# A change to a kernel

A Trainium2 kernel in Tile. Each change is traced through the code before it is run; then its result is given, and at the end why.

## The inputs

From the reference program:

~~~python
D_MODEL = 1024
BATCH = 1
SEQ = 256
DEPTH = 1
D_A = D_MODEL
K_A = 3
D_B = D_MODEL
K_B = 31
N_MEM = 256
N_HEADS = 4
HEAD_DIM = D_MODEL // N_HEADS
D_ATT = N_HEADS * HEAD_DIM
N_BRANCH = 3
D_FF = 2816
K_F = 3
EPS = 1e-6
IN_SPLITS = (3 * D_A, 3 * D_A + 2 * D_B, 3 * D_A + 2 * D_B + D_ATT)
D_IN = 3 * D_A + 2 * D_B + D_ATT + N_BRANCH * D_MODEL
DEPTH_2 = 2
GRID_W = 64
HEAD_DIM_2 = 64
Q_BLOCK = 128
ROPE_THETA = 10000.0
A_HEADS = 8
A_KV_HEADS = 2
B_HEADS = 8
B_Q_RANK = 384
B_KV_RANK = 256
B_NOPE = 64
B_ROPE = 32
B_V = 64
C_HEADS = 16
C_WIN_ROWS = 8
C_WIN_COLS = 16
D_FF_2 = 4 * D_MODEL
A_Q = A_HEADS * HEAD_DIM_2
A_KV = A_KV_HEADS * HEAD_DIM_2
EVEN_SPLITS = (A_Q, A_Q + A_KV, A_Q + 2 * A_KV, A_Q + 2 * A_KV + B_Q_RANK,
               A_Q + 2 * A_KV + B_Q_RANK + B_KV_RANK)
EVEN_IN = A_Q + 2 * A_KV + B_Q_RANK + B_KV_RANK + B_ROPE
MIX_WIDTH = A_HEADS * HEAD_DIM_2 + B_HEADS * B_V
C_WIDTH = C_HEADS * HEAD_DIM_2
N_EVEN = (DEPTH_2 + 1) // 2
def setup_inputs(seed=0):
    out = dict(first_inputs(seed))
    for name, value in second_inputs(seed + 1).items():
        if name != "x":
            out[name + "_2"] = value
    return out
def setup_inputs(seed=0):
    import zlib
    import numpy as np
    out = dict(_drawn_inputs(seed))
    spreads = {}
    factors = {'norm_mem_g': 8.0,
     'b_gate': 8.0,
     'conv_b_bias': 3.004,
     'ln_b_g': 6.469,
     'ln_b_b': 6.22,
     'norm_ffn_g': 3.825,
     'norm_mix_2': 3.0,
     'ev_a_q_norm_2': 8.0,
     'ev_a_k_norm_2': 8.0,
     'ev_b_q_norm_2': 8.0,
     'ev_b_kv_norm_2': 8.0,
     'od_rpb_2': 5.035}
    for name, (base, spread) in spreads.items():
        noise = np.random.default_rng([zlib.crc32(name.encode()), seed]).standard_normal(out[name].shape)
        drawn = base * np.exp(spread * noise) if base else spread * noise
        out[name] = __import__('jax').numpy.asarray(drawn.astype(out[name].dtype))
    for name, factor in factors.items():
        out[name] = (out[name] * factor).astype(out[name].dtype)
    return out
~~~

## The kernel

This version passes the check below. Parts that the changes do not touch are left out, as marked.

~~~python
from contextlib import ExitStack
import concourse.bass as bass
import concourse.tile as tile
from concourse import mybir
from concourse._compat import with_exitstack
F32 = mybir.dt.float32
F32R = mybir.dt.float32r
AF = mybir.ActivationFunctionType
ALU = mybir.AluOpType
AX = mybir.AxisListType
PSUM = bass.MemoryType.PSUM
EPS = 1e-6
LOOK = 2
RAW = 3
UNIT = 2048
VEC_PARTS = [
    ("norm_mem_g", 8), ("norm_mix_g", 8), ("conv_b_w", 248), ("conv_b_bias", 8), ("conv_a_w", 24),
    ("b_gate", 24), ("ln_b_g", 8), ("ln_b_b", 8), ("norm_ffn_g", 8), ("conv_ffn_w", 132),
    ("norm_final_g", 8), ("norm_mix_2", 16), ("ev_b_q_norm_2", 3), ("ev_b_kv_norm_2", 2), ("norm_ffn_2", 16),
]
VEC_AT = {}
_n = 0
# ... lines 23 to 25 left out
NVEC = _n
def unit_order():
    o = []
    for i in range(4):
        o.append(("kvk", i))
    for i in range(4):
        o += [("win", 12 + i), ("win", 16 + i)]
    for i in range(4):
        o.append(("win", 20 + i))
    for cb in range(2):
        for kq in range(2):
# ... lines 37 to 47 left out
    for kq in range(2):
        for cb in range(2):
# ... lines 50 to 58 left out
    for kq in range(2):
        for cb in range(2):
# ... lines 61 to 63 left out
    for i in range(4):
        o += [("odqk", i), ("odqk", 4 + i)]
    for kq in range(2):
        for cb in range(2):
            o.append(("odout", cb, kq))
    o += ffn_order(1)
    return o
def ffn_order(l):
    o = [("fup", l, 0), ("fup", l, 1)]
    for u in range(2, 16):
        o += [("fup", l, u), ("fdown", l, (u - 2) % 2, (u - 2) // 2)]
    o += [("fdown", l, 0, 7), ("fdown", l, 1, 7)]
    return o
@with_exitstack
def kernel_body(ctx: ExitStack, tc: tile.TileContext, a: dict, out: bass.AP):
    nc = tc.nc
    pe, act, dve, pool = nc.tensor, nc.scalar, nc.vector, nc.gpsimd
    const = ctx.enter_context(tc.tile_pool(name="const", bufs=1))
    p_raw = ctx.enter_context(tc.tile_pool(name="raw", bufs=RAW))
    p_hi = ctx.enter_context(tc.tile_pool(name="hi", bufs=LOOK + 1))
    p_lo = ctx.enter_context(tc.tile_pool(name="lo", bufs=LOOK + 1))
    p_big = ctx.enter_context(tc.tile_pool(name="big", bufs=11))
    p_scr = ctx.enter_context(tc.tile_pool(name="scr", bufs=10))
    p_sm = ctx.enter_context(tc.tile_pool(name="sm", bufs=8))
    p_ps = ctx.enter_context(tc.tile_pool(name="ps", bufs=8, space=PSUM))
    ctx.enter_context(tc.manual_schedule())
    def big(shape=(128, 8, 256), dt=F32):
        return p_big.tile(list(shape), dt, tag="big", name="big")
    def scr(shape=(128, 2, 256), dt=F32):
        return p_scr.tile(list(shape), dt, tag="scr", name="scr")
    def small(n, name="sm"):
        return p_sm.tile([128, n], F32, tag="sm", name=name)
    def ps(shape=(128, 2, 256)):
        return p_ps.tile(list(shape), F32, tag="ps", name="ps")
    def unit_src(key):
        k = key[0]
        if k in ("kvk", "win", "wa", "wb", "wc", "up", "uq", "odqk"):
            return a[k][key[1]]
        if k in ("kvv", "wo", "down", "evin", "evout", "odv", "odout"):
            return a[k][key[1], key[2]]
        if k == "evin2":
            return a[k][key[1]]
        if k in ("down5", "ukv"):
            return a[k]
        if k == "fup":
            return a["fup"][key[1], key[2]]
        return a["fdown"][key[1], key[2], key[3]]
    order = unit_order()
    st = {"i": 0, "load": 0, "split": 0}
    raws, parts = {}, {}
    def load_to(n):
        while st["load"] < min(n, len(order)):
            i = st["load"]
            src = unit_src(order[i])
            w = src.shape[1]
            t = p_raw.tile([128, UNIT], F32, tag="raw", name="raw")
            if i < 2:
                for c in range(2):
                    nc.sync.dma_start(out=t[:, c * w // 2:(c + 1) * w // 2], in_=src[:, c * w // 2:(c + 1) * w // 2])
            else:
                nc.sync.dma_start(out=t[:, :w], in_=src)
            raws[i] = (t, w)
            st["load"] += 1
    def split_to(n):
        while st["split"] < min(n, len(order)):
            i = st["split"]
            load_to(i + 1)
            t, w = raws.pop(i)
            hi = p_hi.tile([128, UNIT], F32R, tag="hi", name="hi")
            lo = p_lo.tile([128, UNIT], F32R, tag="lo", name="lo")
            cuts = [0, w // 2, w] if i < 2 else [0, w]
            for c0, c1 in zip(cuts, cuts[1:]):
                act.copy(hi[:, c0:c1], t[:, c0:c1])
                dve.tensor_sub(lo[:, c0:c1], t[:, c0:c1], hi[:, c0:c1].bitcast(F32))
            parts[i] = (hi[:, :w], lo[:, :w])
            st["split"] += 1
    bg = []
    def background(n):
        for _ in range(n):
            if not bg:
                return
            bg.pop(0)()
    def pump():
        split_to(st["i"] + LOOK)
        load_to(st["i"] + LOOK + RAW)
    def take(key, ahead=True, work=0):
        i = st["i"]
        assert order[i] == key, (order[i], key)
        if ahead:
            split_to(i + 1 + LOOK)
            load_to(i + 1 + LOOK + RAW)
        else:
            split_to(i + 1)
        st["i"] += 1
        background(work)
        return parts.pop(i)
    def mm3(out_, sh, sl, mh, ml, first, last):
        pe.matmul(out_, lhsT=sh, rhs=mh, start=first, stop=False)
        pe.matmul(out_, lhsT=sh, rhs=ml, start=False, stop=False)
        pe.matmul(out_, lhsT=sl, rhs=mh, start=False, stop=last)
    def a_mm(out_, w, c, xh, xl, k0, k1, K=8):
        wh, wl = (v.rearrange("p (k c) -> p k c", k=K) for v in w)
        for k in range(k0, k1):
            mm3(out_, wh[:, k, c * 128:(c + 1) * 128], wl[:, k, c * 128:(c + 1) * 128],
                xh[:, k, :], xl[:, k, :], k == 0, k == K - 1)
    def a_unit(key, xh, xl, work=0):
        w = take(key, work=work)
        p = ps()
        for c in range(2):
            a_mm(p[:, c, :], w, c, xh, xl, 0, 8)
        return p
    def b_mm(out_, w, K, xh, xl, k0, t, first, last, c0=0, cols=None):
        wh, wl = (v.rearrange("p (k c) -> p k c", k=K) for v in w)
        n = wh.shape[2] if cols is None else cols
        for k in range(K):
            mm3(out_, xh[:, k0 + k, t * 128:(t + 1) * 128], xl[:, k0 + k, t * 128:(t + 1) * 128],
                wh[:, k, c0:c0 + n], wl[:, k, c0:c0 + n], first and k == 0, last and k == K - 1)
    ident = const.tile([128, 128], F32, name="ident")
    flip = const.tile([128, 128], F32, name="flip")
    vecs = const.tile([128, NVEC], F32, name="vecs")
    ones = const.tile([128, 128], F32, name="ones")
    nhalf = const.tile([128, 256], F32, name="nhalf")
    X = const.tile([128, 2, 1024], F32, name="X")
    gfin = const.tile([128, 1024], F32, name="gfin")
    ropeC = const.tile([128, 2, 64], F32, name="ropeC")
    ropeS = const.tile([128, 2, 64], F32, name="ropeS")
    ropeC2 = const.tile([128, 2, 32], F32, name="ropeC2")
    ropeS2 = const.tile([128, 2, 32], F32, name="ropeS2")
    gq = const.tile([128, 64], F32, name="gq")
    gk = const.tile([128, 64], F32, name="gk")
    mask = const.tile([128, 64], F32, name="mask")
    def vec(name, k):
        c = VEC_AT[name] + k
        return vecs[:, c:c + 1]
    memT = big()
    nc.scalar.dma_start(out=vecs[:, 0:16], in_=a["vecs"][:, 0:16])
    nc.sync.dma_start(out=memT[:, 0:4], in_=a["memT"][:, 0:4])
    load_to(1)
    nc.sync.dma_start(out=memT[:, 4:8], in_=a["memT"][:, 4:8])
    load_to(2)
    nc.sync.dma_start(out=X, in_=a["x"].rearrange("(t p) c -> p t c", p=128))
    nc.scalar.dma_start(out=ident, in_=a["ident"])
    nc.scalar.dma_start(out=vecs[:, 16:], in_=a["vecs"][:, 16:])
    dve.memset(ones, 1.0)
    pool.memset(nhalf, -0.5)
    def power(out_, in_):
        n = in_.shape[-1]
        pool.tensor_tensor(out_, in_, nhalf[:, :n], op=ALU.pow)
    def split_g(hi, lo, src, g):
        act.activation(hi, src, AF.Copy, scale=g)
        dve.scalar_tensor_tensor(lo, src, g, hi.bitcast(F32), op0=ALU.mult, op1=ALU.subtract)
    def split(hi, lo, src):
        act.copy(hi, src)
        dve.tensor_sub(lo, src, hi.bitcast(F32))
    def transposes(src, chunks, sink, idn=None):
        for q in range(0, len(chunks), 2):
            p = ps()
            cs = chunks[q:q + 2]
            for c, ch in enumerate(cs):
                for t in range(2):
                    pe.transpose(p[:, c, t * 128:(t + 1) * 128], src(t, ch), ident if idn is None else idn)
            sink(cs, p)
    def new_xT():
        return big(dt=F32R), big(dt=F32R)
    def t_resid(cb, xh, xl, gcol):
        def sink(cs, p):
            for c, ch in enumerate(cs):
                split_g(xh[:, ch, :], xl[:, ch, :], p[:, c, :], gcol(ch))
        transposes(lambda t, ch: X[:, t, ch * 128:(ch + 1) * 128], [cb * 4 + i for i in range(4)], sink)
    def row_scale(r, n=None):
        p = ps((128, 256))
        for t in range(2):
            pe.matmul(p[:, t * 128:(t + 1) * 128], lhsT=r[:, t:t + 1].to_broadcast([128, 128]), rhs=ident, start=True, stop=True)
        return p
    mh, ml = big(dt=F32R), big(dt=F32R)
    for k in range(8):
        split_g(mh[:, k, :], ml[:, k, :], memT[:, k, :], vec("norm_mem_g", k))
        if k == 3:
            split_to(1)
    split_to(2)
    load_to(2 + RAW)
    kT, qT, vM = big(), big(), big()
    kps = [a_unit(("kvk", 0), mh, ml)]
    sq = big()
    act.activation(sq, memT, AF.Square, scale=1.0 / 32)
    sqs = scr((128, 256))
    dve.tensor_reduce(sqs, sq.rearrange("p c t -> p t c"), axis=AX.X, op=ALU.add)
    mean = ps((128, 256))
    kps.append(a_unit(("kvk", 1), mh, ml))
    pe.matmul(mean, lhsT=ones, rhs=sqs, start=True, stop=True)
    Rm = scr((128, 256))
    dve.tensor_scalar(Rm, mean, EPS, None, op0=ALU.add)
    power(Rm, Rm)
    Rm2 = Rm.unsqueeze(1).to_broadcast([128, 2, 256])
    for i in range(2):
        dve.tensor_tensor(kT[:, 2 * i:2 * i + 2, :], kps[i], Rm2, op=ALU.mult)
    p = ps((128, 256))
    for t in range(2):
        pe.transpose(p[:, t * 128:(t + 1) * 128], Rm[:, t * 128:(t + 1) * 128], ident)
    rm = const.tile([128, 2], F32, name="rm")
    dve.tensor_copy(rm, p.rearrange("p (t c) -> p t c", t=2)[:, :, 0])
    ms = small(2)
    jj = big((128, 1024))
    for t in range(2):
        act.activation(jj, X[:, t, :], AF.Square, scale=1.0 / 32, accum_out=ms[:, t:t + 1])
    pool.tensor_scalar(ms, ms, EPS, None, op0=ALU.add)
    rx = small(2)
    power(rx, ms)
    xn = big((128, 2, 1024))
    for t in range(2):
        dve.tensor_scalar(xn[:, t, :], X[:, t, :], rx[:, t:t + 1], None, op0=ALU.mult)
    for i in range(2, 4):
        p = a_unit(("kvk", i), mh, ml)
        dve.tensor_tensor(kT[:, 2 * i:2 * i + 2, :], p, Rm2, op=ALU.mult)
    xh, xl = new_xT()
    def sink_x(cs, p):
        for c, ch in enumerate(cs):
            split_g(xh[:, ch, :], xl[:, ch, :], p[:, c, :], vec("norm_mix_g", ch))
    transposes(lambda t, ch: xn[:, t, ch * 128:(ch + 1) * 128], list(range(8)), sink_x)
    ub, cv = big(), big()
    def tap(ch, k):
        s = 30 - k
        w = vec("conv_b_w", k * 8 + ch)
        if s == 0:
            return lambda: dve.tensor_scalar(cv[:, ch, :], ub[:, ch, :], w, vec("conv_b_bias", ch), op0=ALU.mult, op1=ALU.add)
        return lambda: dve.scalar_tensor_tensor(cv[:, ch, s:], ub[:, ch, :256 - s], w, cv[:, ch, s:], op0=ALU.mult, op1=ALU.add)
    for i in range(4):
        pu = a_unit(("win", 12 + i), xh, xl, work=3)
        pg = a_unit(("win", 16 + i), xh, xl, work=3)
        sg = scr()
        act.activation(sg, pg, AF.Sigmoid)
        dve.tensor_tensor(ub[:, 2 * i:2 * i + 2, :], pu, sg, op=ALU.mult)
        for k in range(30, -1, -1):
            bg.append(tap(2 * i, k))
            bg.append(tap(2 * i + 1, k))
    for i in range(4):
        p = a_unit(("win", 20 + i), xh, xl, work=5)
        act.copy(qT[:, 2 * i:2 * i + 2, :], p)
    vM = vM.rearrange("p a b -> p (a b)").rearrange("p (t c) -> p t c", t=2)
    for cb in range(2):
        pv = [ps((128, 512)) for _ in range(2)]
        for kq in range(2):
            w = take(("kvv", cb, kq), work=5)
            for t in range(2):
                b_mm(pv[t], w, 4, mh, ml, kq * 4, t, kq == 0, kq == 1)
        for t in range(2):
            act.activation(vM[:, t, cb * 512:(cb + 1) * 512], pv[t], AF.Copy, scale=rm[:, t:t + 1])
    oh, ol = new_xT()
    def cross_head(h):
        s = ps()
        for t in range(2):
            for d in range(2):
                pe.matmul(s[:, t, :], lhsT=qT[:, 2 * h + d, t * 128:(t + 1) * 128], rhs=kT[:, 2 * h + d, :], start=d == 0, stop=d == 1)
        mx = small(2)
        dve.tensor_reduce(mx, s, axis=AX.X, op=ALU.max)
        dve.tensor_scalar(mx, mx, -1.0 / 16, None, op0=ALU.mult)
        pr = scr()
        sm = small(2)
        for t in range(2):
            act.activation(pr[:, t, :], s[:, t, :], AF.Exp, bias=mx[:, t:t + 1], scale=1.0 / 16, accum_out=sm[:, t:t + 1])
        dve.reciprocal(sm, sm)
        for t in range(2):
            dve.tensor_scalar(pr[:, t, :], pr[:, t, :], sm[:, t:t + 1], None, op0=ALU.mult)
        yield
        p = ps()
        for t in range(2):
            for m in range(2):
                pe.transpose(p[:, m, t * 128:(t + 1) * 128], pr[:, t, m * 128:(m + 1) * 128], ident)
        pt = scr()
        act.copy(pt, p)
        yield
        o = ps()
        for d in range(2):
            for m in range(2):
                pe.matmul(o[:, d, :], lhsT=vM[:, m, h * 256 + d * 128:h * 256 + (d + 1) * 128], rhs=pt[:, m, :], start=m == 0, stop=m == 1)
        split(oh[:, 2 * h:2 * h + 2, :], ol[:, 2 * h:2 * h + 2, :], o)
        yield
    ah, al = new_xT()
    for i in range(4):
        head = cross_head(i)
        next(head)
        pc = a_unit(("win", 4 + i), xh, xl, work=4)
        gc = scr()
        act.copy(gc, pc)
        next(head)
        pv = a_unit(("win", 8 + i), xh, xl, work=4)
        gv = scr()
        dve.tensor_tensor(gv, pv, gc, op=ALU.mult)
        ca = scr()
        for c in range(2):
            act.activation(ca[:, c, :], gv[:, c, :], AF.Copy, scale=vec("conv_a_w", 16 + 2 * i + c))
        for s in (1, 2):
            for c in range(2):
                dve.scalar_tensor_tensor(ca[:, c, s:], gv[:, c, :256 - s], vec("conv_a_w", (2 - s) * 8 + 2 * i + c), ca[:, c, s:], op0=ALU.mult, op1=ALU.add)
        next(head)
        pb = a_unit(("win", i), xh, xl, work=4)
        gy = scr()
        dve.tensor_tensor(gy, pb, ca, op=ALU.mult)
        split(ah[:, 2 * i:2 * i + 2, :], al[:, 2 * i:2 * i + 2, :], gy)
    merged = big()
    def gate(u, j, dst):
        p = a_unit(("win", u + j), xh, xl, work=6)
        for c in range(2):
            act.activation(dst[:, c, :], p[:, c, :], AF.Sigmoid, bias=vec("b_gate", (u - 24) * 2 + 2 * j + c))
    for i in range(4):
        sg = scr()
        gate(24, i, sg)
        p = a_unit(("wa", i), ah, al, work=6)
        dve.tensor_tensor(merged[:, 2 * i:2 * i + 2, :], p, sg, op=ALU.mult)
    for i in range(4):
        sg = scr()
        gate(32, i, sg)
        p = a_unit(("wc", i), oh, ol, work=6)
        tm = scr()
        dve.tensor_tensor(tm, p, sg, op=ALU.mult)
        pool.tensor_tensor(merged[:, 2 * i:2 * i + 2, :], merged[:, 2 * i:2 * i + 2, :], tm, op=ALU.add)
    background(len(bg))
    ssum = scr((128, 256))
    dve.tensor_reduce(ssum, cv.rearrange("p c t -> p t c"), axis=AX.X, op=ALU.add)
    sgb = big()
    gate(28, 0, sgb[:, 0:2, :])
    mean = ps((128, 256))
    pe.matmul(mean, lhsT=ones, rhs=ssum, start=True, stop=True)
    mu = scr((128, 256))
    act.activation(mu, mean, AF.Copy, scale=1.0 / 1024)
    dve.tensor_tensor(cv, cv, mu.unsqueeze(1).to_broadcast([128, 8, 256]), op=ALU.subtract)
    sq = big()
    act.activation(sq, cv, AF.Square, scale=1.0 / 32)
    sqs = scr((128, 256))
    dve.tensor_reduce(sqs, sq.rearrange("p c t -> p t c"), axis=AX.X, op=ALU.add)
    gate(28, 1, sgb[:, 2:4, :])
    gate(28, 2, sgb[:, 4:6, :])
    var = ps((128, 256))
    pe.matmul(var, lhsT=ones, rhs=sqs, start=True, stop=True)
    Rl = scr((128, 256))
    dve.tensor_scalar(Rl, var, EPS, None, op0=ALU.add)
    power(Rl, Rl)
    gate(28, 3, sgb[:, 6:8, :])
    bh, bl = new_xT()
    for i in range(4):
        c2 = cv[:, 2 * i:2 * i + 2, :]
        dve.tensor_tensor(c2, c2, Rl.unsqueeze(1).to_broadcast([128, 2, 256]), op=ALU.mult)
        for c in range(2):
            act.activation(cv[:, 2 * i + c, :], cv[:, 2 * i + c, :], AF.Silu, scale=vec("ln_b_g", 2 * i + c), bias=vec("ln_b_b", 2 * i + c))
        split(bh[:, 2 * i:2 * i + 2, :], bl[:, 2 * i:2 * i + 2, :], c2)
    yh, yl = new_xT()
    for i in range(4):
        p = a_unit(("wb", i), bh, bl)
        tm = scr()
        dve.tensor_tensor(tm, p, sgb[:, 2 * i:2 * i + 2, :], op=ALU.mult)
        m2 = merged[:, 2 * i:2 * i + 2, :]
        dve.tensor_tensor(m2, m2, tm, op=ALU.add)
        split(yh[:, 2 * i:2 * i + 2, :], yl[:, 2 * i:2 * i + 2, :], m2)
    def accumulators():
        return {(cb, t): ps((128, 512)) for cb in range(2) for t in range(2)}
    def resid(acc, cb, t, ssq, scale=None):
        xs = X[:, t, cb * 512:(cb + 1) * 512]
        if scale is None:
            dve.tensor_tensor(xs, acc[cb, t], xs, op=ALU.add)
        else:
            dve.scalar_tensor_tensor(xs, acc[cb, t], scale[:, t:t + 1], xs, op0=ALU.mult, op1=ALU.add)
        jk = scr((128, 512))
        act.activation(jk, xs, AF.Square, scale=1.0 / 32, accum_out=ssq[:, 2 * t + cb:2 * t + cb + 1])
    def rms(ssq, dst):
        v = ssq.rearrange("p (t c) -> p t c", t=2)
        pool.tensor_tensor(dst, v[:, :, 0], v[:, :, 1], op=ALU.add)
        pool.tensor_scalar(dst, dst, EPS, None, op0=ALU.add)
        power(dst, dst)
    def last_pair(mm0, mm1, acc, ssq, gcol, scale=None, extra=None):
        nh, nl = new_xT()
        for t in range(2):
            mm0(t)
            resid(acc, 0, t, ssq, scale)
        mm1(0)
        resid(acc, 1, 0, ssq, scale)
        t_resid(0, nh, nl, gcol)
        mm1(1)
        resid(acc, 1, 1, ssq, scale)
        return nh, nl
    def out_units(name, xh, xl, acc, kq):
        for cb in range(2):
            w = take((name, cb, kq))
            for t in range(2):
                b_mm(acc[cb, t], w, 4, xh, xl, kq * 4, t, kq == 0, False)
    def out_last(name, xh, xl, acc, ssq, gcol, kq=1, **kw):
        w = {}
        def mm(cb):
            def go(t):
                if t == 0:
                    w[cb] = take((name, cb, kq) if isinstance(name, str) else name + (cb, kq))
                b_mm(acc[cb, t], w[cb], 4, xh, xl, kq * 4, t, False, True)
            return go
        return last_pair(mm(0), mm(1), acc, ssq, gcol, **kw)
    def first_pair(keys, xh, xl, gcol):
        w = [take(k, ahead=False) for k in keys]
        pp = [[ps((128, 256)) for _ in range(2)] for _ in range(2)]
        for u in range(2):
            for c in range(2):
                a_mm(pp[u][c], w[u], c, xh, xl, 0, 4)
        t_resid(1, xh, xl, gcol)
        for u in range(2):
            for c in range(2):
                a_mm(pp[u][c], w[u], c, xh, xl, 4, 8)
        return pp
    acc = accumulators()
    out_units("wo", yh, yl, acc, 0)
    ssq = small(4)
    gcol = lambda ch: vec("norm_ffn_g", ch)
    xh, xl = out_last("wo", yh, yl, acc, ssq, gcol)
    nc.sync.dma_start(out=gfin, in_=a["gfin1"].to_broadcast([128, 1024]))
    first = first_pair([("up", 0), ("up", 11)], xh, xl, gcol)
    r1 = small(2)
    rms(ssq, r1)
    pR = row_scale(r1)
    R1 = const.tile([128, 256], F32, name="R1")
    act.copy(R1, pR)
    pump()
    def up_post(j, zg, zu, gh, gl):
        zs = []
        for z in (zg, zu):
            s = scr()
            if isinstance(z, list):
                for c in range(2):
                    dve.tensor_tensor(s[:, c, :], z[c], R1, op=ALU.mult)
            else:
                dve.tensor_tensor(s, z, R1.unsqueeze(1).to_broadcast([128, 2, 256]), op=ALU.mult)
            zs.append(s)
        cs = []
        for n, s in enumerate(zs):
            ca = scr()
            for c in range(2):
                act.activation(ca[:, c, :], s[:, c, :], AF.Copy, scale=vec("conv_ffn_w", 88 + 22 * n + 2 * j + c))
            for d in (1, 2):
                for c in range(2):
                    dve.scalar_tensor_tensor(ca[:, c, d:], s[:, c, :256 - d], vec("conv_ffn_w", (2 - d) * 44 + 22 * n + 2 * j + c), ca[:, c, d:], op0=ALU.mult, op1=ALU.add)
            cs.append(ca)
        act.activation(cs[0], cs[0], AF.Silu)
        dve.tensor_tensor(cs[0], cs[0], cs[1], op=ALU.mult)
        split(gh, gl, cs[0])
    grp = {}
    def group(ch):
        g = ch // 8
        if g not in grp:
            grp[g] = new_xT()
        gh, gl = grp[g]
        return gh, gl, ch % 8
    acc = accumulators()
    for j in range(11):
# ... lines 512 to 518 left out
        if j >= 2:
            cb, kq = (j - 2) % 2, (j - 2) // 2
            w = take(("down", cb, kq))
            gh, gl, o = group(4 * kq)
            for t in range(2):
                b_mm(acc[cb, t], w, 4, gh, gl, o, t, kq == 0, False)
    w = take(("down", 1, 4))
    gh, gl, o = group(16)
    for t in range(2):
        b_mm(acc[1, t], w, 4, gh, gl, o, t, False, False)
    w5 = take(("down5",))
    ssq = small(4)
    def mm5(cb):
        return lambda t: b_mm(acc[cb, t], w5, 2, gh, gl, 4, t, False, True, cb * 512, 512)
    gmix = const.tile([128, 8], F32, name="gmix")
    pool.tensor_tensor(gmix, vecs[:, VEC_AT["norm_final_g"]:VEC_AT["norm_final_g"] + 8], vecs[:, VEC_AT["norm_mix_2"]:VEC_AT["norm_mix_2"] + 8], op=ALU.mult)
    gcol = lambda ch: gmix[:, ch:ch + 1]
    xh, xl = last_pair(mm5(0), mm5(1), acc, ssq, gcol)
    for t_, n_ in ((ropeC, "ropeC"), (ropeS, "ropeS"), (ropeC2, "ropeC2"), (ropeS2, "ropeS2"), (mask, "mask"), (flip, "flip")):
        nc.scalar.dma_start(out=t_, in_=a[n_])
    nc.scalar.dma_start(out=gq, in_=a["gq"].to_broadcast([128, 64]))
    nc.scalar.dma_start(out=gk, in_=a["gk"].to_broadcast([128, 64]))
    w = [take(("evin", cb, 0), ahead=False) for cb in range(2)]
    zp = accumulators()
    for cb in range(2):
        for t in range(2):
            b_mm(zp[cb, t], w[cb], 4, xh, xl, 0, t, True, False)
    t_resid(1, xh, xl, gcol)
    pump()
    rf = small(2)
    rms(ssq, rf)
    s2 = small(2)
    for t in range(2):
        yg = big((128, 1024))
        pool.tensor_tensor(yg, X[:, t, :], gfin, op=ALU.mult)
        act.activation(yg, yg, AF.Square, scale=1.0 / 32, accum_out=s2[:, t:t + 1])
    rr = small(2)
    pool.tensor_tensor(rr, rf, rf, op=ALU.mult)
    pool.tensor_tensor(s2, s2, rr, op=ALU.mult)
    pool.tensor_scalar(s2, s2, EPS, None, op0=ALU.add)
    power(s2, s2)
    pool.tensor_tensor(s2, s2, rf, op=ALU.mult)
    z = [big((128, 1440)) for _ in range(2)]
    for cb in range(2):
        wk = take(("evin", cb, 1))
        for t in range(2):
            b_mm(zp[cb, t], wk, 4, xh, xl, 4, t, False, True)
            act.activation(z[t][:, cb * 512:(cb + 1) * 512], zp[cb, t], AF.Copy, scale=s2[:, t:t + 1])
    tabs = []
    for g in (gq, gk):
        tc_ = const.tile([128, 2, 64], F32, name=f"tc{len(tabs)}")
        ts_ = const.tile([128, 2, 64], F32, name=f"ts{len(tabs)}")
# ... lines 571 to 577 left out
        tabs += [tc_, ts_]
    def rotate(dst, src, C, S, heads, d, tmp, tmp2):
        i = d // 4
        dve.tensor_tensor(tmp, src, C.unsqueeze(1).to_broadcast([128, heads, d]), op=ALU.mult)
        for b in range(2):
            for s in range(2):
                o0, o1 = b * 2 * i + s * i, b * 2 * i + (1 - s) * i
                dve.tensor_tensor(tmp2[:, :, o0:o0 + i], src[:, :, o1:o1 + i], S[:, o0:o0 + i].unsqueeze(1).to_broadcast([128, heads, i]), op=ALU.mult)
        dve.tensor_tensor(dst, tmp, tmp2, op=ALU.add)
    rq = const.tile([128, 2, 10], F32, name="rq")
# ... lines 588 to 608 left out
    for kq in range(2):
# ... lines 610 to 616 left out
    def sink_k(cs, p):
        act.copy(kTA, p[:, 0, :])
    transposes(lambda t, ch: kA[:, t, :], [0], sink_k)
    def sink_q(cs, p):
        act.copy(qTA[:, cs[0]:cs[0] + 2, :], p)
    transposes(lambda t, ch: qA[:, t, ch * 128:(ch + 1) * 128], [0, 1, 2, 3], sink_q)
    class Head:
        def __init__(self, q, k, v, scale, o, slot, sums, bias=None):
            self.a = (q, k, v, scale, o, slot, sums, bias)
        def scores(self):
# ... lines 627 to 643 left out
        def turn(self):
            p = ps()
            for t in range(2):
                for m in range(2):
                    pe.transpose(p[:, m, t * 128:(t + 1) * 128], self.p[:, t, m * 128:(m + 1) * 128], ident)
            self.pt = scr()
            act.copy(self.pt, p)
        def values(self):
            q, k, v, scale, o, slot, sums, bias = self.a
            for t in range(2):
                for m in range(2):
                    pe.matmul(o[:, t, slot, :], lhsT=self.pt[:, m, t * 128:(t + 1) * 128], rhs=v(m), start=m == 0, stop=m == 1)
# ... lines 656 to 671 left out
    def head_group(g):
        if g not in groups:
            groups[g] = (ps((128, 2, 4, 64)), p_sm.tile([128, 2, 4], F32, tag="sm", name="sums"))
        return groups[g]
    def finish_group(oT, c0, idn=None):
        def go(g):
            o, sums = groups.pop(g)
            dve.reciprocal(sums, sums)
            m = scr((128, 2, 4, 64))
            dve.tensor_tensor(m, o, sums.unsqueeze(3).to_broadcast([128, 2, 4, 64]), op=ALU.mult)
            mf = m.rearrange("p t h d -> p t (h d)")
            hi, lo = oT
            def sink(cs, p):
                c = c0 + 2 * g
                split(hi[:, c:c + 2, :], lo[:, c:c + 2, :], p)
            transposes(lambda t, ch: mf[:, t, ch * 128:(ch + 1) * 128], [0, 1], sink, idn)
        return go
    def make_a(h):
        o, sums = head_group(h // 4)
        b = 64 * (h // 4)
        return Head(lambda t: qTA[b:b + 64, h % 4, t * 128:(t + 1) * 128], kTA[b:b + 64, :],
                    lambda m: z[m][:, 640 + b:704 + b], 0.125, o, h % 4, sums)
# ... lines 694 to 696 left out
    rc = const.tile([128, 2, 2], F32, name="rc")
# ... lines 698 to 707 left out
            def sink(cs, p):
                for c, ch in enumerate(cs):
                    g = vec("ev_b_q_norm_2", ch) if ch < 3 else vec("ev_b_kv_norm_2", ch - 3)
                    split_g(cT[0][:, ch, :], cT[1][:, ch, :], p[:, c, :], g)
# ... lines 712 to 748 left out
    def make_b(h):
        o, sums = head_group(h // 4)
        return Head(lambda t: qTB[0:96, h, t * 128:(t + 1) * 128], kTB[0:96, h, :],
                    lambda m: vB[:, m, h * 64:(h + 1) * 64], 96 ** -0.5, o, h % 4, sums)
    acc = {}
    def fill_b(i):
        if i in (2, 5):
            cb = (i - 2) // 3
            for t in range(2):
                acc[cb, t] = ps((128, 512))
            w = take(("evout", cb, 0))
            for t in range(2):
                b_mm(acc[cb, t], w, 4, oT[0], oT[1], 0, t, True, False)
    attention(8, make_b, finish_group(oT, 4), fill_b)
    ssq = small(4)
    gcol = lambda ch: vec("norm_ffn_2", ch)
    xh, xl = out_last("evout", oT[0], oT[1], acc, ssq, gcol)
    def relu_ffn(l, xh, xl, ssq, gcol, next_ssq, next_gcol, side):
        first = first_pair([("fup", l, 0), ("fup", l, 1)], xh, xl, gcol)
        r = small(2)
        v = ssq.rearrange("p (t c) -> p t c", t=2)
        pool.tensor_tensor(r, v[:, :, 0], v[:, :, 1], op=ALU.add)
        pool.tensor_scalar(r, r, EPS, None, op0=ALU.add)
        power(r, r)
        r2 = const.tile([128, 2], F32, name=f"r2_{l}")
        pool.tensor_tensor(r2, r, r, op=ALU.mult)
        pump()
        grp = {}
        def group(ch):
            if ch // 8 not in grp:
                grp[ch // 8] = new_xT()
            gh, gl = grp[ch // 8]
            return gh, gl, ch % 8
        def post(u, p):
            s = scr()
            gh, gl, o = group(2 * u)
            if isinstance(p, list):
                for c in range(2):
                    act.activation(s[:, c, :], p[c], AF.Relu)
            else:
                act.activation(s, p, AF.Relu)
            dve.tensor_tensor(s, s, s, op=ALU.mult)
            split(gh[:, o:o + 2, :], gl[:, o:o + 2, :], s)
        post(0, first[0])
        post(1, first[1])
        acc = accumulators()
        for u in range(2, 16):
            post(u, a_unit(("fup", l, u), xh, xl))
            cb, kq = (u - 2) % 2, (u - 2) // 2
            w = take(("fdown", l, cb, kq))
            gh, gl, o = group(4 * kq)
            for t in range(2):
                b_mm(acc[cb, t], w, 4, gh, gl, o, t, kq == 0, False)
            side(u)
        gh, gl, o = group(28)
        w = {}
        def mm(cb):
            def go(t):
                if t == 0:
                    w[cb] = take(("fdown", l, cb, 7))
                b_mm(acc[cb, t], w[cb], 4, gh, gl, o, t, False, True)
            return go
        if next_gcol is not None:
            return last_pair(mm(0), mm(1), acc, next_ssq, next_gcol, scale=r2)
        for cb in range(2):
            for t in range(2):
                mm(cb)(t)
                resid(acc, cb, t, next_ssq, r2)
    ssq2 = small(4)
    gcol2 = lambda ch: vec("norm_mix_2", 8 + ch)
    xh, xl = relu_ffn(0, xh, xl, ssq, gcol, ssq2, gcol2, lambda u: None)
    ssq, gcol = ssq2, gcol2
    nc.sync.dma_start(out=gfin, in_=a["gfin2"].to_broadcast([128, 1024]))
    bias = {}
    def load_bias(h):
        b = scr()
        for t in range(2):
            for r in range(2):
                src = bass.AP(a["rpb"].tensor, (h * 15 + 6 - 2 * t + r) * 127, [[1, 64], [127, 4], [1, 64]])
                nc.sync.dma_start(out=b[64 * r:64 * r + 64, t, :].rearrange("p (r c) -> p r c", r=4), in_=src)
        for t in range(2):
            b3 = b[:, t, :].rearrange("p (r c) -> p r c", r=4)
            pool.tensor_tensor(b3, b3, mask.unsqueeze(1).to_broadcast([128, 4, 64]), op=ALU.add)
        bias[h] = b
    w = [take(("odv", cb, 0), ahead=False) for cb in range(2)]
    vp = accumulators()
    for cb in range(2):
        for t in range(2):
            b_mm(vp[cb, t], w[cb], 4, xh, xl, 0, t, True, False)
    t_resid(1, xh, xl, gcol)
    pump()
    rn = small(2)
    rms(ssq, rn)
    vO = big((128, 2, 1024))
    for cb in range(2):
        wk = take(("odv", cb, 1))
        for t in range(2):
            b_mm(vp[cb, t], wk, 4, xh, xl, 4, t, False, True)
            act.activation(vO[:, t, cb * 512:(cb + 1) * 512], vp[cb, t], AF.Copy, scale=rn[:, t:t + 1])
    pR = row_scale(rn)
    Rk, Rq = const.tile([128, 256], F32, name="Rk"), const.tile([128, 256], F32, name="Rq")
    act.copy(Rk, pR)
    act.activation(Rq, pR, AF.Copy, scale=0.125)
    qO, kO = big(), big()
    def qk_units(i):
        p = a_unit(("odqk", i), xh, xl)
        for t in range(2):
            sl = slice(t * 128, (t + 1) * 128)
            dve.tensor_tensor(qO[:, 2 * i:2 * i + 2, sl][:, :, ::-1], p[:, :, sl], Rq[:, sl].unsqueeze(1).to_broadcast([128, 2, 128]), op=ALU.mult)
        p = a_unit(("odqk", 4 + i), xh, xl)
        dve.tensor_tensor(kO[:, 2 * i:2 * i + 2, :], p, Rk.unsqueeze(1).to_broadcast([128, 2, 256]), op=ALU.mult)
    qk_units(0)
    oT = new_xT()
    acc = {}
    def make_o(h):
        if h + 2 < 16:
            load_bias(h + 2)
        o, sums = head_group(h // 4)
        b = 64 * (h % 2)
        return Head(lambda t: qO[b:b + 64, h // 2, t * 128:(t + 1) * 128], kO[b:b + 64, h // 2, :],
                    lambda m: vO[:, m, h * 64:(h + 1) * 64], 1.0, o, h % 4, sums, bias.pop(h))
    def fill_o(i):
        if i in (1, 5, 9):
            qk_units((i + 3) // 4)
        if i in (13, 15):
            cb = (i - 13) // 2
            for t in range(2):
                acc[cb, t] = ps((128, 512))
            w = take(("odout", cb, 0))
            for t in range(2):
                b_mm(acc[cb, t], w, 4, oT[0], oT[1], 0, t, True, False)
# ... lines 880 to 883 left out
    gcol = lambda ch: vec("norm_ffn_2", 8 + ch)
    xh, xl = out_last("odout", oT[0], oT[1], acc, ssq, gcol)
# ... lines 886 to 890 left out
        for cb in range(2):
# ... lines 892 to 894 left out
def _layout(inputs):
# ... lines 896 to 898 left out
    def pack_a(w, n=256):
        K, C = w.shape
        return w.reshape(K // 128, 128, C // n, n).transpose(2, 1, 0, 3).reshape(C // n, 128, K // 128 * n)
    def pack_b(w, n=512, kq=4):
        K, C = w.shape
        return w.reshape(K // (128 * kq), kq, 128, C // n, n).transpose(3, 0, 2, 1, 4).reshape(C // n, K // (128 * kq), 128, kq * n)
    def rows(w):
        return w.reshape(-1, 128).T
# ... lines 907 to 952 left out
def kernel(**inputs):
# ... lines 954 to 959 left out
    for name, v in _layout(inputs).items():
        arrays[f"in_{name}_dram"] = v
        args[name] = nc.dram_tensor(f"in_{name}_dram", v.shape, _mybir.dt.from_np(v.dtype), kind="ExternalInput").ap()
    out = nc.dram_tensor("out_0_dram", (256, 1024), F32, kind="ExternalOutput").ap()
# ... lines 964 to 968 left out
~~~

## The check

Each version is built for the chip and then run in the instruction-level simulator with its race detector on. The run must end, and the outputs must be finite and agree with the reference within bounds. A version can fail by a data race, a semaphore race, a deadlock, NaN or inf, wrong values, a read of memory that it has not written, or a refusal by the build. The simulator fills memory that was never written with NaN and refuses most reads of bytes that still belong to an earlier tile. Tile gives a tile its slot at its first write; tiles of one tag take their slots in the order in which the code first writes them, while other ready work may be reordered; a deadlock over slots is found when the kernel is built.

## Change 1, to the kernel above

~~~diff
--- before.py
+++ after.py
@@ -10,8 +10,8 @@
 AX = mybir.AxisListType
 PSUM = bass.MemoryType.PSUM
 EPS = 1e-6
-LOOK = 2
-RAW = 3
+LOOK = 3
+RAW = 2
 UNIT = 2048
 VEC_PARTS = [
     ("norm_mem_g", 8), ("norm_mix_g", 8), ("conv_b_w", 248), ("conv_b_bias", 8), ("conv_a_w", 24),
@@ -82,7 +82,7 @@
     p_raw = ctx.enter_context(tc.tile_pool(name="raw", bufs=RAW))
     p_hi = ctx.enter_context(tc.tile_pool(name="hi", bufs=LOOK + 1))
     p_lo = ctx.enter_context(tc.tile_pool(name="lo", bufs=LOOK + 1))
-    p_big = ctx.enter_context(tc.tile_pool(name="big", bufs=11))
+    p_big = ctx.enter_context(tc.tile_pool(name="big", bufs=10))
     p_scr = ctx.enter_context(tc.tile_pool(name="scr", bufs=10))
     p_sm = ctx.enter_context(tc.tile_pool(name="sm", bufs=8))
     p_ps = ctx.enter_context(tc.tile_pool(name="ps", bufs=8, space=PSUM))
@@ -117,13 +117,12 @@
             src = unit_src(order[i])
             w = src.shape[1]
             t = p_raw.tile([128, UNIT], F32, tag="raw", name="raw")
-            if i < 2:
-                for c in range(2):
-                    nc.sync.dma_start(out=t[:, c * w // 2:(c + 1) * w // 2], in_=src[:, c * w // 2:(c + 1) * w // 2])
-            else:
+            if i > 0:
                 nc.sync.dma_start(out=t[:, :w], in_=src)
             raws[i] = (t, w)
             st["load"] += 1
+            if i == 1:
+                nc.sync.dma_start(out=X, in_=a["x"].rearrange("(t p) c -> p t c", p=128))
     def split_to(n):
         while st["split"] < min(n, len(order)):
             i = st["split"]
@@ -131,10 +130,9 @@
             t, w = raws.pop(i)
             hi = p_hi.tile([128, UNIT], F32R, tag="hi", name="hi")
             lo = p_lo.tile([128, UNIT], F32R, tag="lo", name="lo")
-            cuts = [0, w // 2, w] if i < 2 else [0, w]
-            for c0, c1 in zip(cuts, cuts[1:]):
-                act.copy(hi[:, c0:c1], t[:, c0:c1])
-                dve.tensor_sub(lo[:, c0:c1], t[:, c0:c1], hi[:, c0:c1].bitcast(F32))
+            if i > 0:
+                act.copy(hi[:, :w], t[:, :w])
+                dve.tensor_sub(lo[:, :w], t[:, :w], hi[:, :w].bitcast(F32))
             parts[i] = (hi[:, :w], lo[:, :w])
             st["split"] += 1
     bg = []
@@ -195,17 +193,20 @@
     def vec(name, k):
         c = VEC_AT[name] + k
         return vecs[:, c:c + 1]
-    memT = big()
-    nc.scalar.dma_start(out=vecs[:, 0:16], in_=a["vecs"][:, 0:16])
-    nc.sync.dma_start(out=memT[:, 0:4], in_=a["memT"][:, 0:4])
-    load_to(1)
-    nc.sync.dma_start(out=memT[:, 4:8], in_=a["memT"][:, 4:8])
-    load_to(2)
-    nc.sync.dma_start(out=X, in_=a["x"].rearrange("(t p) c -> p t c", p=128))
-    nc.scalar.dma_start(out=ident, in_=a["ident"])
-    nc.scalar.dma_start(out=vecs[:, 16:], in_=a["vecs"][:, 16:])
     dve.memset(ones, 1.0)
     pool.memset(nhalf, -0.5)
+    act.activation(gq[:, 0:1], ones[:, 0:1], AF.Square)
+    memT = big()
+    load_to(1)
+    raw0 = raws[0][0]
+    src0 = unit_src(order[0])
+    nc.sync.dma_start(out=vecs[:, 0:16], in_=a["vecs"][:, 0:16])
+    for q in range(4):
+        nc.sync.dma_start(out=memT[:, 2 * q:2 * q + 2], in_=a["memT"][:, 2 * q:2 * q + 2])
+        nc.sync.dma_start(out=raw0[:, q * 512:(q + 1) * 512], in_=src0[:, q * 512:(q + 1) * 512])
+    load_to(2)
+    nc.sync.dma_start(out=ident, in_=a["ident"])
+    nc.sync.dma_start(out=vecs[:, 16:], in_=a["vecs"][:, 16:])
     def power(out_, in_):
         n = in_.shape[-1]
         pool.tensor_tensor(out_, in_, nhalf[:, :n], op=ALU.pow)
@@ -235,11 +236,21 @@
         for t in range(2):
             pe.matmul(p[:, t * 128:(t + 1) * 128], lhsT=r[:, t:t + 1].to_broadcast([128, 128]), rhs=ident, start=True, stop=True)
         return p
+    def token_rms(parts, dst):
+        p = ps((128, 2, 2))
+        for t in range(2):
+            pe.matmul(p[:, t, :], lhsT=parts[:, t * 128:(t + 1) * 128], rhs=ones[:, 0:2], start=True, stop=True)
+        dve.tensor_scalar(dst, p[:, :, 0], EPS, None, op0=ALU.add)
+        power(dst, dst)
     mh, ml = big(dt=F32R), big(dt=F32R)
+    split_to(1)
+    h0, l0 = parts[0]
     for k in range(8):
         split_g(mh[:, k, :], ml[:, k, :], memT[:, k, :], vec("norm_mem_g", k))
-        if k == 3:
-            split_to(1)
+        if k % 2:
+            sl = slice(k // 2 * 512, k // 2 * 512 + 512)
+            act.copy(h0[:, sl], raw0[:, sl])
+            dve.tensor_sub(l0[:, sl], raw0[:, sl], h0[:, sl].bitcast(F32))
     split_to(2)
     load_to(2 + RAW)
     kT, qT, vM = big(), big(), big()
@@ -248,20 +259,14 @@
     act.activation(sq, memT, AF.Square, scale=1.0 / 32)
     sqs = scr((128, 256))
     dve.tensor_reduce(sqs, sq.rearrange("p c t -> p t c"), axis=AX.X, op=ALU.add)
-    mean = ps((128, 256))
     kps.append(a_unit(("kvk", 1), mh, ml))
-    pe.matmul(mean, lhsT=ones, rhs=sqs, start=True, stop=True)
+    rm = const.tile([128, 2], F32, name="rm")
+    token_rms(sqs, rm)
     Rm = scr((128, 256))
-    dve.tensor_scalar(Rm, mean, EPS, None, op0=ALU.add)
-    power(Rm, Rm)
+    act.copy(Rm, row_scale(rm))
     Rm2 = Rm.unsqueeze(1).to_broadcast([128, 2, 256])
     for i in range(2):
         dve.tensor_tensor(kT[:, 2 * i:2 * i + 2, :], kps[i], Rm2, op=ALU.mult)
-    p = ps((128, 256))
-    for t in range(2):
-        pe.transpose(p[:, t * 128:(t + 1) * 128], Rm[:, t * 128:(t + 1) * 128], ident)
-    rm = const.tile([128, 2], F32, name="rm")
-    dve.tensor_copy(rm, p.rearrange("p (t c) -> p t c", t=2)[:, :, 0])
     ms = small(2)
     jj = big((128, 1024))
     for t in range(2):
@@ -288,8 +293,8 @@
             return lambda: dve.tensor_scalar(cv[:, ch, :], ub[:, ch, :], w, vec("conv_b_bias", ch), op0=ALU.mult, op1=ALU.add)
         return lambda: dve.scalar_tensor_tensor(cv[:, ch, s:], ub[:, ch, :256 - s], w, cv[:, ch, s:], op0=ALU.mult, op1=ALU.add)
     for i in range(4):
-        pu = a_unit(("win", 12 + i), xh, xl, work=3)
-        pg = a_unit(("win", 16 + i), xh, xl, work=3)
+        pu = a_unit(("win", 12 + i), xh, xl, work=7)
+        pg = a_unit(("win", 16 + i), xh, xl, work=5)
         sg = scr()
         act.activation(sg, pg, AF.Sigmoid)
         dve.tensor_tensor(ub[:, 2 * i:2 * i + 2, :], pu, sg, op=ALU.mult)
@@ -297,13 +302,13 @@
             bg.append(tap(2 * i, k))
             bg.append(tap(2 * i + 1, k))
     for i in range(4):
-        p = a_unit(("win", 20 + i), xh, xl, work=5)
+        p = a_unit(("win", 20 + i), xh, xl, work=7)
         act.copy(qT[:, 2 * i:2 * i + 2, :], p)
     vM = vM.rearrange("p a b -> p (a b)").rearrange("p (t c) -> p t c", t=2)
     for cb in range(2):
         pv = [ps((128, 512)) for _ in range(2)]
         for kq in range(2):
-            w = take(("kvv", cb, kq), work=5)
+            w = take(("kvv", cb, kq), work=7)
             for t in range(2):
                 b_mm(pv[t], w, 4, mh, ml, kq * 4, t, kq == 0, kq == 1)
         for t in range(2):
@@ -342,11 +347,11 @@
     for i in range(4):
         head = cross_head(i)
         next(head)
-        pc = a_unit(("win", 4 + i), xh, xl, work=4)
+        pc = a_unit(("win", 4 + i), xh, xl, work=3)
         gc = scr()
         act.copy(gc, pc)
         next(head)
-        pv = a_unit(("win", 8 + i), xh, xl, work=4)
+        pv = a_unit(("win", 8 + i), xh, xl, work=3)
         gv = scr()
         dve.tensor_tensor(gv, pv, gc, op=ALU.mult)
         ca = scr()
@@ -356,24 +361,24 @@
             for c in range(2):
                 dve.scalar_tensor_tensor(ca[:, c, s:], gv[:, c, :256 - s], vec("conv_a_w", (2 - s) * 8 + 2 * i + c), ca[:, c, s:], op0=ALU.mult, op1=ALU.add)
         next(head)
-        pb = a_unit(("win", i), xh, xl, work=4)
+        pb = a_unit(("win", i), xh, xl, work=3)
         gy = scr()
         dve.tensor_tensor(gy, pb, ca, op=ALU.mult)
         split(ah[:, 2 * i:2 * i + 2, :], al[:, 2 * i:2 * i + 2, :], gy)
     merged = big()
     def gate(u, j, dst):
-        p = a_unit(("win", u + j), xh, xl, work=6)
+        p = a_unit(("win", u + j), xh, xl, work=7)
         for c in range(2):
             act.activation(dst[:, c, :], p[:, c, :], AF.Sigmoid, bias=vec("b_gate", (u - 24) * 2 + 2 * j + c))
     for i in range(4):
         sg = scr()
         gate(24, i, sg)
-        p = a_unit(("wa", i), ah, al, work=6)
+        p = a_unit(("wa", i), ah, al, work=5)
         dve.tensor_tensor(merged[:, 2 * i:2 * i + 2, :], p, sg, op=ALU.mult)
     for i in range(4):
         sg = scr()
         gate(32, i, sg)
-        p = a_unit(("wc", i), oh, ol, work=6)
+        p = a_unit(("wc", i), oh, ol, work=5)
         tm = scr()
         dve.tensor_tensor(tm, p, sg, op=ALU.mult)
         pool.tensor_tensor(merged[:, 2 * i:2 * i + 2, :], merged[:, 2 * i:2 * i + 2, :], tm, op=ALU.add)
@@ -393,12 +398,11 @@
     dve.tensor_reduce(sqs, sq.rearrange("p c t -> p t c"), axis=AX.X, op=ALU.add)
     gate(28, 1, sgb[:, 2:4, :])
     gate(28, 2, sgb[:, 4:6, :])
-    var = ps((128, 256))
-    pe.matmul(var, lhsT=ones, rhs=sqs, start=True, stop=True)
+    rv = small(2)
+    token_rms(sqs, rv)
+    gate(28, 3, sgb[:, 6:8, :])
     Rl = scr((128, 256))
-    dve.tensor_scalar(Rl, var, EPS, None, op0=ALU.add)
-    power(Rl, Rl)
-    gate(28, 3, sgb[:, 6:8, :])
+    act.copy(Rl, row_scale(rv))
     bh, bl = new_xT()
     for i in range(4):
         c2 = cv[:, 2 * i:2 * i + 2, :]
@@ -455,16 +459,31 @@
             return go
         return last_pair(mm(0), mm(1), acc, ssq, gcol, **kw)
     def first_pair(keys, xh, xl, gcol):
-        w = [take(k, ahead=False) for k in keys]
         pp = [[ps((128, 256)) for _ in range(2)] for _ in range(2)]
+        w = [take(keys[0], ahead=False)]
+        for c in range(2):
+            a_mm(pp[0][c], w[0], c, xh, xl, 0, 4)
+        t_resid(1, xh, xl, gcol)
+        pump()
+        w.append(take(keys[1], ahead=False))
+        for c in range(2):
+            a_mm(pp[1][c], w[1], c, xh, xl, 0, 4)
         for u in range(2):
-            for c in range(2):
-                a_mm(pp[u][c], w[u], c, xh, xl, 0, 4)
-        t_resid(1, xh, xl, gcol)
-        for u in range(2):
-            for c in range(2):
-                a_mm(pp[u][c], w[u], c, xh, xl, 4, 8)
+            for k in range(4, 8):
+                for c in range(2):
+                    a_mm(pp[u][c], w[u], c, xh, xl, k, k + 1)
+        pump()
         return pp
+    def first_b(keys, xh, xl, gcol):
+        acc = accumulators()
+        for cb in range(2):
+            w = take(keys[cb], ahead=cb == 1)
+            for t in range(2):
+                b_mm(acc[cb, t], w, 4, xh, xl, 0, t, True, False)
+                if cb == 0 and t == 0:
+                    t_resid(1, xh, xl, gcol)
+                    pump()
+        return acc
     acc = accumulators()
     out_units("wo", yh, yl, acc, 0)
     ssq = small(4)
@@ -477,7 +496,6 @@
     pR = row_scale(r1)
     R1 = const.tile([128, 256], F32, name="R1")
     act.copy(R1, pR)
-    pump()
     def up_post(j, zg, zu, gh, gl):
         zs = []
         for z in (zg, zu):
@@ -538,13 +556,7 @@
         nc.scalar.dma_start(out=t_, in_=a[n_])
     nc.scalar.dma_start(out=gq, in_=a["gq"].to_broadcast([128, 64]))
     nc.scalar.dma_start(out=gk, in_=a["gk"].to_broadcast([128, 64]))
-    w = [take(("evin", cb, 0), ahead=False) for cb in range(2)]
-    zp = accumulators()
-    for cb in range(2):
-        for t in range(2):
-            b_mm(zp[cb, t], w[cb], 4, xh, xl, 0, t, True, False)
-    t_resid(1, xh, xl, gcol)
-    pump()
+    zp = first_b([("evin", 0, 0), ("evin", 1, 0)], xh, xl, gcol)
     rf = small(2)
     rms(ssq, rf)
     s2 = small(2)
@@ -772,7 +784,6 @@
         power(r, r)
         r2 = const.tile([128, 2], F32, name=f"r2_{l}")
         pool.tensor_tensor(r2, r, r, op=ALU.mult)
-        pump()
         grp = {}
         def group(ch):
             if ch // 8 not in grp:
@@ -830,13 +841,7 @@
             b3 = b[:, t, :].rearrange("p (r c) -> p r c", r=4)
             pool.tensor_tensor(b3, b3, mask.unsqueeze(1).to_broadcast([128, 4, 64]), op=ALU.add)
         bias[h] = b
-    w = [take(("odv", cb, 0), ahead=False) for cb in range(2)]
-    vp = accumulators()
-    for cb in range(2):
-        for t in range(2):
-            b_mm(vp[cb, t], w[cb], 4, xh, xl, 0, t, True, False)
-    t_resid(1, xh, xl, gcol)
-    pump()
+    vp = first_b([("odv", 0, 0), ("odv", 1, 0)], xh, xl, gcol)
     rn = small(2)
     rms(ssq, rn)
     vO = big((128, 2, 1024))
~~~

### Trace

1. Hunks in order.
- LOOK 2→3 and RAW 3→2: tags hi and lo go from 3 to 4 slots each, raw from 3 to 2.
- big goes from 11 to 10 slots.
- `load_to`: unit 0 gets a tile but no DMA; X is loaded after unit 1.
- `split_to`: unit 0 gets hi/lo tiles but no writes.
- Preamble: a Square on `gq[:, 0:1]`, raw0 and memT in quarters, all loads on sync.
- `token_rms` is new; the memT loop splits unit 0 by quarters.
- Rm, rm and Rl come from `token_rms` and `row_scale`.
- `work=` counts change for background taps.
- `first_pair` is reordered with two pumps; `first_b` is new; the pumps after R1 and r2, and in the evin and odv blocks, go.

2. Space. hi and lo add 8 KiB each per partition; raw and big lose 8 KiB each. The net is 16 − 16 = 0, so the space total does not move.

3. Unit 0. Is every byte written before a read? `kvk` is a `pack_a` result with K/128 = 8 and n = 256, so w = 2048. Four DMAs of 512 columns cover raw0. In the k loop, k = 1, 3, 5, 7 give slices 0:512, 512:1024, 1024:1536 and 1536:2048 of h0 and l0. `raws.pop(0)` only drops the dictionary entry; `raw0` keeps the tile. Unit 2 takes raw0's slot in `load_to(2 + RAW)`, written after those reads. Covered in full.

4. Preamble. `ones` is memset before the Square reads it, and gq is overwritten later by its DMA. The first vecs DMA covers columns 0:16, and `norm_mem_g` is first in VEC_PARTS, so its 8 columns are in. X is defined before `load_to(2)` runs.

5. Raw and hi/lo with the new depths. After `split_to(2)`, `load_to(4)` loads units 2 and 3: two raw slots. `take` of unit 0 splits to 4, so hi holds 0..3: four slots. It then loads to 6, units 4 and 5. At a middle `take` of i, splits reach i+3, and the slot of i−1 is reused after its matmuls. In `first_pair`, with w[0] = i, the pump splits i+1..i+3: four tiles with w[0]. Loads reach i+5: two raw. The second take splits nothing new; the last pump writes i+4 after w[0]'s final matmul. These requests fit.

6. `first_b`. `take(..., ahead=False)` for i, the pump after t = 0 splits to i+3, and t = 1 still reads i, whose slot is not requested. At cb = 1, `ahead=True` asks for i+4, placed after both t of cb = 0. Four accumulators take four banks, leaving four for `t_resid`. Nothing blocks.

7. `token_rms`. Does its orientation hold? lhsT is [128 channel partitions, 128 tokens], rhs is `ones[:, 0:2]`, and the output is [128 tokens, 2]. It gives each token's sum in partition form. The second matmul's start clears bits of the bank, not data, and the first group is already complete (the Trainium skill's PSUM page). DVE adds EPS into SBUF, and Pool raises to −0.5 in SBUF, so Pool never touches PSUM. `row_scale(rm)` uses ident to put the values back into rows. Values agree with the old mean and transpose.

8. `first_pair` sums. Each `pp[u][c]` is its own ps tile, so interleaving c within k does not put two open groups in one bank. k = 0 starts and k = 7 stops; k runs 0..3 and then 4..7 once each. The second half reads chunks 4..7 of both token halves after `t_resid(1, ...)`. Sound.

9. big, with 10 slots. Which tiles are live at each first write? memT, mh and ml make 3; sq makes 4; kT makes 5; jj and xn stay within 5. memT ends with the Square, sq with its reduce, and jj with the second Square. At xh and xl the live set is mh, ml, kT, xn, xh, xl: 6. After the transposes xn goes. ub and cv bring it to mh, ml, kT, xh, xl, ub, cv = 7. qT makes 8. vM is first written after the cb = 0 sums: 9. After the last kvv unit mh and ml end, leaving kT, qT, vM, xh, xl, ub, cv = 7.

10. Cross-head loop, i = 0. The third `next(head)` runs `split(oh..., ol...)`: 9 live. Then `split(ah[:, 2 * i:...], al[:, 2 * i:...], gy)` writes ah, making 10, and al, making 11. Only 10 slots exist. Can any of the other ten be released by then?
- kT, qT: read by `cross_head(1)` to `cross_head(3)`.
- vM: its columns `h * 256` are read by heads 1 to 3.
- xh, xl: read by `("win", 5)` and onward, then the gates.
- cv: read until the layer norm.
- oh, ol: read by the wc units. ah: read by wa.
- ub: read by the taps.

11. Taps. Could the higher `work=` counts finish ub early? The queue receives 4 × 62 = 248. During the win loop, i = 0 pops none, and i = 1, 2, 3 pop 12 each: 36. qT units pop 28: 64. kvv units pop 28: 92. The i = 0 head pops 3 + 3 + 3: 101. So 147 taps remain, later on DVE than the subtraction writing al. ub is not free.

12. Follow the wait. The write is `dve.tensor_sub(lo, src, hi.bitcast(F32))` with lo = al. Every possible release lies behind it in code order: later taps on DVE for ub; for kT and qT, head 3's scores, reached after `dve.tensor_reduce`, `dve.reciprocal` and other DVE work of heads 1 and 2. The kernel enters `tc.manual_schedule()`, and the DVE queue is strict FIFO. With issue in written order DVE stands at al's write, and the instructions that would free a slot stand behind it: a cycle. If the build let the blocked write be passed, heads 1 to 3 could release kT and the version could proceed; that is the one escape.

13. Was 11 the former need? The same set in the code before the change counts 11, matching `bufs=11` exactly; no release was moved earlier by this diff. The old value had no spare slot here.

14. Later big phases: after the heads kT, qT and vM go, and xh, xl, ub, cv, oh, ol, ah, al, merged make 9. The first FFN has xh, xl and at most three groups of two: 8. The attention middle is partly left out and not counted.

15. Weighing. The split, PSUM and new statistics changes close. The fault met first is the eleventh live big tile at al's first write with ten slots. The forecast is a deadlock over slots, found at build; the doubt left is whether the scheduler may move later work past that write.

Verdict before the run: it deadlocks (chance of passing: 10 in 100).

### Result

The version deadlocked.

~~~text
DeadlockException: Deadlock detected!
Tile big_1347 (needed by I-1565, InstTensorTensor from kernel.py::218) is waiting for a slot of tag 'big' (without tag= or offset=, a tile's tag is its name) of pool 'big' (bufs=10); all of that tag's slots are held by big_1344, big_1345, big_1346, big_150, big_151, big_152, big_408, big_409, big_446, big_447.
Tile raw_1585 (needed by I-1586, InstDMACopy from kernel.py::121) is waiting for a slot of tag 'raw' (without tag= or offset=, a tile's tag is its name) of pool 'raw' (bufs=2); all of that tag's slots are held by raw_1434, raw_1508.
If the tiles on a line above must be live at the same time, raise bufs= for their tag or give some of them another tag.
  line 969, in kernel: with _tile.TileContext(nc) as tc:
~~~

## Trying a fix

Step 10 found this fault. big_1347 is al, first written by the subtraction in `split`. The ten holders read as kT, qT, vM (150 to 152), xh, xl (408, 409), ub, cv (446, 447), oh, ol and ah (1344 to 1346). raw_1585 waits behind that write.

~~~diff
--- before.py
+++ after.py
@@ -342,5 +342,5 @@
             for m in range(2):
                 pe.matmul(o[:, d, :], lhsT=vM[:, m, h * 256 + d * 128:h * 256 + (d + 1) * 128], rhs=pt[:, m, :], start=m == 0, stop=m == 1)
-        split(oh[:, 2 * h:2 * h + 2, :], ol[:, 2 * h:2 * h + 2, :], o)
+        act.copy(qT[:, 2 * h:2 * h + 2, :], o)
         yield
     ah, al = new_xT()
@@ -366,4 +366,6 @@
         dve.tensor_tensor(gy, pb, ca, op=ALU.mult)
         split(ah[:, 2 * i:2 * i + 2, :], al[:, 2 * i:2 * i + 2, :], gy)
+    for h in range(4):
+        split(oh[:, 2 * h:2 * h + 2, :], ol[:, 2 * h:2 * h + 2, :], qT[:, 2 * h:2 * h + 2, :])
     merged = big()
     def gate(u, j, dst):
~~~

Each head has finished reading its own two qT chunks before its output lands there, so the loop holds nine big tiles. The splits after it can use the slots of kT and vM, and merged is the tenth. Ten slots then suffice here and no space is added. The risk is the partly left-out even attention, which may need an eleventh slot that this deadlock hid. Chance of passing: 64 in 100.

The patched version passed the check.

The run confirms that ten big slots suffice, the left-out even attention included. The forecast's "merged is the tenth" counts one too many: the splits after the loop end `qT`, so at `merged`'s first write the live set is `xh`, `xl`, `ub`, `cv`, `ah`, `al`, `oh`, `ol` and `merged`, nine tiles; the patched version was not run on a chip. The patch cures the slot cycle for the check and keeps LOOK, RAW and `bufs=10`. It gives up splitting each head inside the loop and adds four ACT copies. Another place, which was not run, is `gy`: four pairs staged in one big F32 tile, with `ah` and `al` split after the loop.

## Why change 1 failed

The rule comes from the message: all slots of a tag are held while another tile needs one, and when no holder can be released without that tile's write, the build stops. It decides the case because every holder's last use comes after `al`'s first write in code order, on work that stands behind it. Before the change `bufs=11` gave exactly the slot that this set needs, and nothing in the change ended one of its tiles sooner.

On a chip. The build stops while the instructions are being ordered, so no program exists and nothing reaches a chip.

The trace in hindsight. The forecast of a deadlock was right, and by the true cause. Steps 10 and 11 decided it: their counts of live tiles and remaining taps hold.

Step 5 is false in "the pump splits i+1..i+3": the preceding `take` of i−1 with `ahead=True` has already split through i+2, so the first pump newly splits only i+3. Its count of four held tiles stands. Step 9 overcounts in "kT makes 5": the Square and the reduce that end `memT` and `sq` come before `kT`'s first write, so only `mh`, `ml` and `kT` are live there; the later counts do not rest on it.

Step 12's open doubt, whether later work could pass the blocked write, is settled by the message: the build did not free a slot that way. Step 14 left the attention middle uncounted; the patched version passed with ten slots, so that part needs no eleventh there.

To carry over. When a change lowers `bufs` of a tag shared by long-lived tiles, count the live tiles at each first write, interleaved loops included, and check that some holder's last use comes before the write that needs the extra slot.
